# A change to a kernel

A Trainium2 kernel in raw Bass. Each change is traced through the code before it is run; then its result is given, and at the end why.

## The inputs

From the reference program:

~~~python
D_MODEL = 1024
BATCH = 1
SEQ = 256
DEPTH = 1
HEAD_DIM = 64
N_DIFF_HEADS = D_MODEL // 2 // (2 * HEAD_DIM)
DIFF_WIDTH = N_DIFF_HEADS * 2 * HEAD_DIM
N_DIL_HEADS = D_MODEL // 2 // HEAD_DIM
DIL_WIDTH = N_DIL_HEADS * HEAD_DIM
MIX_WIDTH = DIFF_WIDTH + DIL_WIDTH
DIL_PATTERNS = ((128, 1), (512, 4), (2048, 16))
N_BUCKETS = 32
REL_MAX_DIST = 1024
Q_BLOCK = 128
N_EXPERTS = 16
EC_K = 2
D_FF = 256 * ((8 * D_MODEL // 3 + 255) // 256)
NORM_EPS = 1e-6
SUBLN_EPS = 1e-5
NEG = -1e30
DEPTH_2 = 2
GRID_W = 64
CTX_LEN = 256
N_MIXERS = 3
ROPE_THETA = 10000.0
LN_EPS = 1e-5
RMS_EPS = 1e-6
D_FF_2 = 4 * D_MODEL
MLA_HEADS = 8
MLA_Q_RANK = 512
MLA_KV_RANK = 256
MLA_NOPE = 128
MLA_ROPE = 64
MLA_V = 128
NA_HEADS = 16
NA_HEAD_DIM = D_MODEL // NA_HEADS
NA_WIN_ROWS = 8
NA_WIN_COLS = 16
GQA_HEAD_DIM = 128
GQA_Q_HEADS = D_MODEL // GQA_HEAD_DIM
GQA_KV_HEADS = GQA_Q_HEADS // 4
GQA_GROUP = GQA_Q_HEADS // GQA_KV_HEADS
_drawn_inputs = setup_inputs
def setup_inputs(seed=0):
    out = dict(first_inputs(seed))
    for name, value in second_inputs(seed + 1).items():
        if name != "x":
            out[name + "_2"] = value
    return out
def setup_inputs(seed=0):
    import zlib
    import numpy as np
    out = dict(_drawn_inputs(seed))
    spreads = {}
    factors = {'lam_q1': 3.134,
     'lam_q2': 8.0,
     'subln_g': 4.225,
     'norm2_g': 3.586,
     'norm_f_g': 2.85,
     'mla_q_norm_2': 8.0,
     'mla_kv_norm_2': 8.0,
     'na_b_qkv_2': 8.0,
     'na_rpb_2': 8.0}
    for name, (base, spread) in spreads.items():
        noise = np.random.default_rng([zlib.crc32(name.encode()), seed]).standard_normal(out[name].shape)
        drawn = base * np.exp(spread * noise) if base else spread * noise
        out[name] = __import__('jax').numpy.asarray(drawn.astype(out[name].dtype))
    for name, factor in factors.items():
        out[name] = (out[name] * factor).astype(out[name].dtype)
    return out
~~~

## The kernel

This version passes the check below. Parts that the changes do not touch are left out, as marked.

~~~python
from contextlib import ExitStack
import numpy as np
import concourse.bass as bass
from concourse import mybir
F32 = mybir.dt.float32
ALU = mybir.AluOpType
ACT = mybir.ActivationFunctionType
AX = mybir.AxisListType
P = 128
D = 1024
KC = D // P
S = 256
NT = S // P
HD = 64
DIFF_HEADS, DIL_HEADS = 4, 8
HALF_W = D // 2
N_IN = 3 * D
# ... lines 18 to 29 left out
SLOTS, SLOT = 8, 3072
# ... lines 31 to 36 left out
V_ADA, V_N1, V_N2, V_C, V_SUB, V_QN, V_KVN, V_BQKV, V_LN, V_NF, V_ALL = 0, 96, 104, 112, 128, 129, 133, 135, 159, 223, 231
# ... lines 38 to 64 left out
        self.sem, self.names, self.done = sem, list(names), 0
# ... lines 66 to 73 left out
        self.sem, self.n = sem, 0
# ... lines 75 to 77 left out
class Job:
    def __init__(self, mms, evac, on, last_of=()):
        self.mms, self.evac, self.on, self.last_of = mms, evac, on, last_of
def build(nc, A):
    ctx = ExitStack()
    with nc.Block(no_gpsimd_drain=True) as block, ctx:
        def sem(name):
            return ctx.enter_context(nc.semaphore(name))
        def sb(name, shape, on=None):
            return (on or ctx).enter_context(nc.sbuf_tensor(name, [P] + list(shape), F32))
        ps = ctx.enter_context(nc.psum_tensor("ps", [P, 8, 512], F32))
        ring = sb("ring", [SLOTS, SLOT])
# ... lines 90 to 96 left out
        kTc = sb("kTc", [KC, S])
        kpeTc = sb("kpeTc", [S])
        vac = sb("vac", [NT, D])
# ... lines 100 to 103 left out
        slot_loaded = [sem(f"slot{i}_loaded") for i in range(SLOTS)]
        job_done = Count(sem("job_done"))
        job_act = Count(sem("job_act_evac"))
        job_dve = Count(sem("job_dve_evac"))
# ... lines 108 to 119 left out
        combined = Count(sem("mlp_combined"))
# ... lines 121 to 129 left out
        def plan(src, cols):
            n = len(pieces)
            pieces.append((src, cols))
            loads[n % SLOTS] += 1
            arrival[n] = 16 * loads[n % SLOTS]
            return n
        class Loop:
# ... lines 137 to 146 left out
            def arrived(self, pe, m, i):
                pe.wait_ge(slot_loaded[(self.n0 + i) % SLOTS], m * (16 * len(self.srcs) // SLOTS) + arrival[self.n0 + i])
# ... lines 149 to 156 left out
            def feed(self, sp):
                assert fed[0] == self.n0 + SLOTS, (fed[0], self.n0)
                n = len(self.srcs)
                def load(m, i, after, turn):
                    s, value, per = self.used[after]
                    src, cols = self.srcs[i](m)
                    dst = slot(self.n0 + i, cols)
                    if len(src.shape) == 3:
                        dst = dst.rearrange("p (k f) -> p k f", k=src.shape[1])
                    sp.wait_ge(s, turn * per + value)
                    sp.dma_start(dst, src).then_inc(slot_loaded[(self.n0 + i) % SLOTS], 16)
                with sp.Fori(0, self.turns - 1) as m:
                    for i in range(SLOTS, n):
                        load(m, i, i - SLOTS, m)
                    for i in range(SLOTS):
                        load(m + 1, i, n - SLOTS + i, m)
                for i in range(SLOTS, n):
                    load(self.turns - 1, i, i - SLOTS, self.turns - 1)
                fed[0] = self.n0 + n * self.turns
        def slot(n, cols):
            return ring[:, n % SLOTS, 0:cols]
        def feed(sp, limit=None):
            while fed[0] < len(pieces) and (limit is None or fed[0] < limit):
                n = fed[0]
                if pieces[n] is None or (n >= SLOTS and n - SLOTS not in released):
                    return
                if n >= SLOTS:
                    sp.wait_ge(*released[n - SLOTS])
                src, cols = pieces[n]
                dst = slot(n, cols)
                if len(src.shape) == 3:
                    dst = dst.rearrange("p (k f) -> p k f", k=src.shape[1])
                sp.dma_start(dst, src).then_inc(slot_loaded[n % SLOTS], 16)
                fed[0] += 1
        def arrived(pe, n):
            pe.wait_ge(slot_loaded[n % SLOTS], arrival[n])
        class Run:
# ... lines 194 to 202 left out
            def out_of(self, eng, i):
                j = self.jobs[i]
                s = job_act if j.on == "act" else job_dve
                eng.wait_ge(s.sem, self.first[j.on] + self.pos[i])
            def finished(self, eng):
                for on, s in (("act", job_act), ("dve", job_dve)):
                    if self.count[on]:
                        eng.wait_ge(s.sem, self.first[on] + self.count[on])
# ... lines 211 to 229 left out
            def ev(self, eng, on, lo=0, hi=None):
                for i, j in list(enumerate(self.jobs))[lo:hi]:
                    if j.on == on:
                        eng.wait_ge(job_done.sem, self.base + i + 1)
                        s = job_act if on == "act" else job_dve
                        j.evac(ps[:, self.banks[i % len(self.banks)], :]).then_inc(s.sem, 1)
        class Pass(Run):
# ... lines 237 to 239 left out
            def part(self, i):
# ... lines 241 to 263 left out
            def ev(self, eng, on):
                for i, j in enumerate(self.jobs):
                    if j.on == on:
                        eng.wait_ge(job_done.sem, self.base + (i // self.per + 1) * self.per)
                        j.evac(self.part(i)).then_inc((job_act if on == "act" else job_dve).sem, 1)
        class Turned(Pass):
# ... lines 270 to 288 left out
            def pe(self, pe, normed):
                for t in range(NT):
                    normed(pe, t)
                    for c in range(KC):
                        last = nc.tensor.transpose(self.part(c)[:, t * P:t * P + P], self.y[:, t, c * P:(c + 1) * P], ident)
                        if t == NT - 1:
                            last.then_inc(job_done.sem, 1)
            def pe_together(self, pe):
                for c in range(KC):
                    for t in range(NT):
                        last = nc.tensor.transpose(self.part(c)[:, t * P:t * P + P], self.y[:, t, c * P:(c + 1) * P], ident)
                    last.then_inc(job_done.sem, 1)
        class TurnedProducts:
            def __init__(self, name, ids, run_t, hT, T, sums, parts, out):
                self.ids, self.run_t, self.T, self.sums, self.parts, self.out = ids, run_t, T, sums, parts, out
                self.turned_sums, self.weight_sums, self.done, self.combined, self.stored = \
                    (sem(f"{name}_{n}") for n in ("turned_sums", "weight_sums", "products_done", "combined", "stored"))
# ... lines 306 to 312 left out
            def pe(self, pe, rows_free):
                H, T, run_t = self.H, self.T, self.run_t
                for g in range(len(self.ids)):
# ... lines 316 to 318 left out
                    if g >= 4:
                        pe.wait_ge(self.combined, g - 3)
# ... lines 321 to 341 left out
            def act(self, act):
                for g in range(len(self.ids)):
                    act.wait_ge(self.combined, g + 1)
                    for f in range(2):
                        last = self.out(g, f, self.parts[:, 2 * f:2 * f + 2, :])
                    last.then_inc(self.stored, 1)
            def add_weights(self, dve, g):
                arrived(dve, self.ids[g])
                if g >= 2:
                    dve.wait_ge(self.done, g - 1)
                W, sums = self.weights(g)
                nc.vector.tensor_tensor(sums[1], W["21"], W["22"], ALU.add)
                link(dve, nc.vector.tensor_tensor(sums[3], W["11"], W["21"], ALU.subtract))
                nc.vector.tensor_tensor(sums[2], sums[1], W["11"], ALU.subtract).then_inc(self.weight_sums, 1)
                dve.wait_ge(self.weight_sums, 2 * g + 1)
                nc.vector.tensor_tensor(sums[4], W["12"], sums[2], ALU.subtract).then_inc(self.weight_sums, 1)
            def turn_sums(self, dve):
                H, T, run_t = self.H, self.T, self.run_t
                for c in range(4):
                    run_t.out_of(dve, c)
                nc.vector.tensor_tensor(T[1], H["12"], H["11"], ALU.subtract).then_inc(self.turned_sums, 1)
                run_t.finished(dve)
                nc.vector.tensor_tensor(T[3], H["22"], H["12"], ALU.subtract).then_inc(self.turned_sums, 1)
                dve.wait_ge(self.turned_sums, 2)
                nc.vector.tensor_tensor(T[2], H["22"], T[1], ALU.subtract).then_inc(self.turned_sums, 1)
                dve.wait_ge(self.turned_sums, 3)
                nc.vector.tensor_tensor(T[4], H["21"], T[2], ALU.subtract).then_inc(self.turned_sums, 1)
            def combine(self, dve, g):
                parts = self.parts
                bank = 2 * (g % 4)
                b0, b1 = ps[:, bank, :], ps[:, bank + 1, :]
                def two(y):
                    return y.rearrange("p (i s) -> p i s", i=2)
                def both(y):
                    return y.rearrange("p (i s) -> p i s", i=1).to_broadcast([P, 2, P])
                dve.wait_ge(self.done, g + 1)
                if g >= 1:
                    dve.wait_ge(self.stored, g)
                link(dve, nc.vector.tensor_copy(parts[:, 7, :], b0[:, 0:P]))
                link(dve, nc.vector.tensor_tensor(parts[:, 0:7:6, :], two(b0[:, P:3 * P]), both(parts[:, 7, :]), ALU.add))
                link(dve, nc.vector.tensor_tensor(parts[:, 5, :], parts[:, 6, :], b0[:, 3 * P:4 * P], ALU.add))
                link(dve, nc.vector.tensor_tensor(parts[:, 3:5, :], parts[:, 5:7, :], both(b1[:, 0:P]), ALU.add))
                nc.vector.tensor_tensor(parts[:, 1:3, :], parts[:, 4:6, :], two(b1[:, P:3 * P]), ALU.add)\
                  .then_inc(self.combined, 1)
# ... lines 386 to 394 left out
        def to_act(out, scale=1.0, bias=0.0, cols=None):
            return lambda bank: nc.scalar.activation(out, bank if cols is None else bank[:, 0:cols],
                                                     ACT.Identity, bias=bias, scale=scale)
        def to_dve(out, scale=None, bias=None, cols=None):
# ... lines 399 to 408 left out
        def turn(i, out, scale=None, bias=None, cols=None):
            if i % 2 == 0:
                return to_act(out, 1.0 if scale is None else scale, 0.0 if bias is None else bias, cols), "act"
            return to_dve(out, scale, bias, cols), "dve"
        def transposes(n, src, dst, scale=None, bias=None):
            jobs = []
            for c in range(n):
                mms = [((P, t * P, t * P + P), src(t, c), ident, True, True, True, None) for t in range(NT)]
                ev, on = turn(c, dst(c), scale and scale(c), bias and bias(c), S)
                jobs.append(Job(mms, ev, on))
            return jobs
        def vc(i):
            return vcol[:, i:i + 1]
        class Attention:
# ... lines 423 to 430 left out
            def finished(self, eng):
                eng.wait_ge(out_done.sem, self.b["o"] + len(self.units))
            def pe(self, pe):
                for _ in self.pe_units(pe):
                    pass
# ... lines 436 to 478 left out
            def act(self, act):
                for _ in self.act_units(act):
                    pass
# ... lines 482 to 498 left out
            def dve_units(self, dve, own, tally):
# ... lines 500 to 507 left out
                def results(u):
# ... lines 509 to 511 left out
                    for t in range(unit["nt"]):
                        out = unit["out"](t)
                        o = 256 * (u % 2) + t * P
                        part = ps[:, self.bank + 3, o:o + out.shape[1]]
# ... lines 516 to 546 left out
        class PairAttention:
            PROBS, TURNS = 3, 3
# ... lines 549 to 554 left out
            def finished(self, eng):
                eng.wait_ge(self.out, len(self.pairs))
# ... lines 557 to 604 left out
            def act(self, act):
                for u in range(len(self.units) + 1):
                    if u < len(self.units):
                        for b in range(2):
                            probs = self.probs[:, u % self.PROBS, b, :]
                            act.wait_ge(self.top, 2 * u + b + 1)
                            if u >= 4:
                                act.wait_ge(self.inverse, 2 * (u - 4) + b + 1)
                            nc.scalar.activation(probs, probs, ACT.Exp, bias=self.column(0, u, b), scale=-1.0,
                                                 accum_out=self.column(1, u, b)).then_inc(self.exped, 1)
                    if u >= 1:
                        for b in range(2):
                            self.copy(act, u - 1, b).then_inc(self.copied, 1)
            def dve(self, dve):
                for u in range(len(self.units) + 1):
                    if u < len(self.units):
# ... lines 621 to 627 left out
                        for b in range(2):
                            probs = self.probs[:, u % self.PROBS, b, :]
# ... lines 630 to 632 left out
                            nc.vector.tensor_scalar(probs, probs, self.column(2, u, b), None, ALU.mult).then_inc(self.scaled, 1)
# ... lines 634 to 639 left out
        class HeadPairs:
            PROBS, TURNS = 3, 2
# ... lines 642 to 647 left out
            def finished(self, eng):
                eng.wait_ge(self.out, self.pairs)
# ... lines 650 to 690 left out
            def act(self, act):
                for u in range(len(self.units) + 1):
# ... lines 693 to 702 left out
                    if u >= 1:
                        j, t = divmod(u - 1, NT)
                        for b in range(2):
# ... lines 706 to 709 left out
                            nc.scalar.activation(self.probsT[j % 2][:, b, :, t * P:t * P + P],
                                                 ps[:, 4 + i % self.TURNS, :].rearrange("p (c q) -> p c q", c=4),
                                                 ACT.Identity).then_inc(self.copied, 1)
            def dve(self, dve):
# ... lines 714 to 723 left out
                for u in range(n):
                    tops(u)
                    for b in range(2):
                        probs = self.probs[:, u % self.PROBS, b, :]
# ... lines 728 to 730 left out
                        nc.vector.tensor_scalar(probs, probs, self.column(2, u, b), None, ALU.mult).then_inc(self.scaled, 1)
# ... lines 732 to 734 left out
        class FirstAttention:
# ... lines 736 to 744 left out
            def finished(self, eng):
                eng.wait_ge(self.out, len(self.units))
# ... lines 747 to 789 left out
            def act(self, act, between):
                n = len(self.units)
                for u in range(n + 1):
                    if u < n:
                        for b in range(2):
                            for t in range(NT):
                                probs = self.probs[u % 3][:, b, t * S:t * S + S]
# ... lines 797 to 801 left out
                    if u >= 1:
                        for b, i in enumerate(self.turns[u - 1]):
# ... lines 804 to 806 left out
                            nc.scalar.activation(self.probsT[(u - 1) % 2][:, b, :, :].rearrange("p c q -> p (c q)"),
                                                 ps[:, 2 + i % 2, :], ACT.Identity).then_inc(self.copied, 1)
                    between(act, u)
            def dve(self, dve):
                n = len(self.units)
                for u in range(n + 1):
# ... lines 813 to 820 left out
                    for b in range(2):
                        for t in range(NT):
                            nc.vector.tensor_tensor_reduce(self.probs[u % 3][:, b, t * S:t * S + S], ps[:, b, t * S:t * S + S],
# ... lines 824 to 831 left out
                    for b in range(2):
                        for t in range(NT):
                            part = self.probs[u % 3][:, b, t * S:t * S + S]
                            inv = self.columns(2, u, 2 * b + t, 1)
                            if b and unit["lam"] is not None:
                                whole = self.probs[u % 3][:, 0, t * S:t * S + S]
                                dve.wait_ge(self.scaled, 4 * u + t + 1)
                                last = nc.vector.scalar_tensor_tensor(whole, part, inv, whole, ALU.mult, ALU.add)
                            else:
                                last = nc.vector.tensor_scalar(part, part, inv, None, ALU.mult)
# ... lines 842 to 852 left out
        def view(tile, a, b):
            return tile[:, :, :].rearrange("p k s -> p (k s)")[:, 0:a * b].rearrange("p (a b) -> p a b", a=a)
        def rms_names(n):
            return [f"sq{i}" for i in range(n)] + ["sd"]
        def rms_act(act, acts, dves, srcs, junk, at):
            for i, src in enumerate(srcs):
# ... lines 859 to 926 left out
        def plan_ada(layer, lo, hi):
            for i in range(lo, hi):
                half, k = divmod(i, KC)
                ada_ids[layer].append(plan(ada_w[layer, k * P:(k + 1) * P, half * N_IN:(half + 1) * N_IN], N_IN))
        def ada_piece(pe, layer, i, base, bank0, first=0, last_k=KC - 1):
# ... lines 932 to 934 left out
            for b in range(8):
                j = b % 4
                last = nc.tensor.matmul(ps[32 * j:32 * j + 32, bank0 + b // 4, 0:ADA_W], scp[:, k, :],
                                        slot(n, N_IN)[:, ADA_W * b:ADA_W * b + ADA_W], start=(k == first), stop=(k == last_k))
            last.then_inc(ada_done.sem, 1)
            released[n] = (ada_done.sem, base + i + 1)
        def ada_jobs(layer, half, rows):
            jobs = []
            for b in range(2):
                chunk = 24 * half + 12 * b
                mms = [((P, P * c, P * c + P), rows[:, b, P * c:P * c + P], ident, True, True, True, None) for c in range(3)]
                def ev(bank, chunk=chunk):
                    src = bank[:, 0:ADA_W].rearrange("p (c j s) -> p j c s", c=3, j=4)[:, :, :, 0:2]
                    dst = modc[:, layer, chunk:chunk + 12, :].rearrange("p (j c) s -> p j c s", c=3)
                    add = vcol[:, V_ADA + 48 * layer + chunk:V_ADA + 48 * layer + chunk + 12]\
                        .rearrange("p (j c o) -> p j c o", c=3, o=1).to_broadcast([P, 4, 3, 2])
                    return nc.vector.tensor_tensor(dst, src, add, ALU.add)
                jobs.append(Job(mms, ev, "dve"))
            return jobs
# ... lines 954 to 960 stand in the diff
            where = {}
            for lo in range(0, KC, rows):
                hi = min(lo + rows, KC)
                n = plan(w[:, lo:hi, :], (hi - lo) * D)
# ... lines 965 to 971 left out
        def sq_at(where, k, lo, hi):
            n, r = where[k]
            return slot(n, SLOT)[:, r * D + lo:r * D + hi]
        rows_loaded = sem("rows_loaded")
        later_loaded = sem("later_rows_loaded")
# ... lines 977 to 983 stand in the diff
        table_ready = sem("bias_table_turned")
        half0_out = sem("ada_half0_out")
# ... lines 986 to 989 left out
        hT = sb("hT", [KC, S], first)
        early = ExitStack()
        qkT = sb("qkT", [16, S], early)
        vv = sb("vv", [NT, D], early)
        window = sb("window", [12, WIN], early)
        probs = sb("probs", [2, 512], early)
        probsT = sb("probsT", [2, 512], early)
        parts = sb("table_parts", [2, 512], early)
        vrow = view(kTc, 4, 512)[:, 3, 0:2 * P].rearrange("p (a b) -> p a b", a=2)
# ... lines 999 to 1001 left out
        lamv = probsT[:, 0, 0:4 * HD].rearrange("p (a d) -> p a d", a=4)
        junk = view(probs, 1, D)[:, 0, :]
        a1 = Steps(sem("p1_act"), ["sq0", "sd", "h1", "silu", "lam"])
        v1 = Steps(sem("p1_dve"), ["zeros", "var", "inv", "h0", "cols", "lamsum", "scp"])
        t1 = sem("p1_table_stored")
        win_loaded = sem("window_loaded")
        cjobs = [Job([((P, 0, P), vrow[:, 0, :], ident, True, True, True, None)], to_dve(vcol[:, 0:P], cols=P), "dve"),
                 Job([((P, 0, V_ALL - P), vrow[0:V_ALL - P, 1, :], ident[0:V_ALL - P, 0:V_ALL - P], True, True, True, None)],
                     to_dve(vcol[:, P:V_ALL], cols=V_ALL - P), "dve")]
        tjobs = [Job([((12, 0, REL), rel_b[0:32, :], hot[0:32, 0:REL], True, True, False, None)],
                     lambda bank: nc.vector.tensor_tensor(plog[0:12, 0:REL], bank[0:12, 0:REL], plog[0:12, 0:REL], ALU.add),
# ... lines 1013 to 1042 stand in the diff
            pe.wait_ge(rows_loaded, 16 * 6)
            run_v.pe(pe)
            run_v.finished(pe)
            pe.wait_ge(table_loaded, 16 * 3)
# ... lines 1047 to 1066 stand in the diff
                sp.dma_start(x[:, t, :], x_dram[:, t, :]).then_inc(x_loaded[t], 16)
            sp.wait_ge(rows_loaded, 16 * 6)
            feed(sp, SLOTS)
            sp.dma_start(cx[:, :, :], A["ctx_2"].rearrange("b (t p) d -> p (b t) d", p=P)).then_inc(cx_loaded, 16)
            run_b.finished(sp)
            sp.dma_start(table_dram, plog[0:12, :]).then_inc(t1, 16)
# ... lines 1073 to 1078 stand in the diff
            feed(sp)
        @block.scalar
        def _(act):
# ... lines 1082 to 1084 left out
            rows = [("ada_b_2", V_ADA, 96), ("norm1_g", V_N1, 8), ("norm2_g", V_N2, 8), ("c_2", V_C, 8),
# ... lines 1086 to 1104 left out
            nc.scalar.activation(h[:, 1, :], x[:, 1, :], ACT.Identity, scale=small[:, 1:2]).then_inc(a1.sem, a1("h1"))
            run_h.ev(act, "act")
            load_rows(rows[5:], later_loaded)
            for i, name in enumerate(("lam_q1", "lam_k1", "lam_q2", "lam_k2")):
                load(lamv[:, i, :], A[name].partition_broadcast(P), lam_loaded)
            act.dma_start(w_r[:, :, :], A["w_router"].rearrange("l (k p) e -> p (l k) e", p=P)).then_inc(wr_loaded, 16)
            act.wait_ge(v1.sem, v1.at("cols"))
            nc.scalar.activation(small[:, 44:60], vcol[:, V_C:V_C + 16], ACT.Exp, scale=-1.0)\
# ... lines 1113 to 1119 stand in the diff
            nc.vector.memset(zeros[:, :], 0.0).then_inc(v1.sem, v1("zeros"))
            nc.vector.memset(scp[:, :, :], 0.0)
            dve.wait_ge(x_loaded[1], 16)
# ... lines 1123 to 1129 left out
            nc.vector.reciprocal(small[:, 0:NT], small[:, 0:NT]).then_inc(v1.sem, v1("inv"))
            dve.wait_ge(v1.sem, v1.at("inv"))
            nc.vector.tensor_scalar(h[:, 0, :], x[:, 0, :], small[:, 0:1], None, ALU.mult).then_inc(v1.sem, v1("h0"))
# ... lines 1133 to 1139 stand in the diff
            nc.vector.reduce_sum(small[:, 4:6], lam4[:, :, 0, :], AX.X).then_inc(v1.sem, v1("lamsum"))
            dve.wait_ge(a1.sem, a1.at("silu"))
            link(dve, nc.vector.tensor_scalar(small[:, 44:60], small[:, 44:60], 1.0, None, ALU.add))
            link(dve, nc.vector.reciprocal(small[:, 44:60], small[:, 44:60]))
            dve.wait_ge(v1.sem, v1.at("cols"))
            nc.vector.tensor_tensor(scp[:, :, 0:2], vcol[:, V_C:V_C + 16].rearrange("p (s k) -> p k s", s=2),
                                    small[:, 44:60].rearrange("p (s k) -> p k s", s=2), ALU.mult)\
              .then_inc(v1.sem, v1("scp"))
# ... lines 1148 to 1154 stand in the diff
        units = []
        for hh in range(DIFF_HEADS + DIL_HEADS // 2):
            diff = hh < DIFF_HEADS
# ... lines 1158 to 1167 left out
            def evac(bank, hh=hh, diff=diff):
                if diff:
                    return nc.vector.tensor_copy(mix[:, :, P * hh:P * hh + P], bank.rearrange("p (t f) -> p t f", t=NT))
                return nc.vector.tensor_copy(hT[:, hh, :], bank)
            units.append({"qk": qk, "lam": small[:, 60:61] if diff else None, "table": table, "values": values, "evac": evac})
        ada_base = ada_done.take(16)
        ada1_base = ada_done.take(2 * KC)
        rows0 = view(vac, 4, ADA_W)
        def row_out(row, bank, eng):
            src = ps[:, bank, 0:ADA_W]
            return nc.scalar.activation(row, src, ACT.Identity) if eng == "act" else nc.vector.tensor_copy(row, src)
# ... lines 1179 to 1186 left out
                row_out(rows0[:, 1, :], 7, "act").then_inc(half0_out, 1)
        probs1 = [probs[:, :, :]] + [view(kTc, 4, 512)[:, 2 * n:2 * n + 2, :] for n in range(2)]
        probsT1 = [probsT[:, :, :].rearrange("p b (c q) -> p b c q", c=2), parts[:, 0:2, :].rearrange("p b (c q) -> p b c q", c=2)]
# ... lines 1190 to 1196 stand in the diff
        def _(sp):
            feed(sp)
        @block.scalar
# ... lines 1200 to 1225 left out
        def plan_mla(ids, *names):
            for name in names:
                if name == "o":
                    ids["o"] = plan_square(A["mla_w_o_2"].rearrange("l (k p) f -> p (l k) f", p=P))
                elif name in ("o0", "o1", "o2"):
# ... lines 1231 to 1233 left out
                    n = plan(w[:, lo:hi, :], (hi - lo) * D)
                    ids.setdefault("o", {}).update({k: (n, k - lo) for k in range(lo, hi)})
                else:
                    ids[name] = [plan(*src) for src in mla_sources()[name]]
# ... lines 1238 to 1250 left out
        def plan_expert(e):
            for i in range(PIECES):
                if e == 0 and i < EARLY:
                    continue
                moe_ids[e, i] = plan(*moe_piece(e, i))
                plan_mla(ids_c, *CTX_AFTER.get((e, i), ()))
                for after, which in ((KEYS_AFTER, 1), (VALUES_AFTER, 2)):
                    if (e, i) in after:
                        name = after[e, i]
                        r = int(name[2])
                        ids_c[name] = plan(A["na_w_qkv_2"][0, 2 * r * P:2 * (r + 1) * P, D * which:D * (which + 1)]
# ... lines 1262 to 1265 left out
        for d in range(2):
            for i in range(PIECES):
                pair_at[d, i] = len(pair_srcs)
                pair_srcs.append(lambda m, d=d, i=i: moe_piece(m * 2 + (LEAD + d), i))
                if i in MLP_AFTER:
                    w, g = MLP_AFTER[i]
                    pair_at[d, "mlp", i] = len(pair_srcs)
                    pair_srcs.append(lambda m, w=w, g=2 * d + g: mlp_piece(0, w, m * 4 + g))
# ... lines 1274 to 1282 left out
        def plan_mlp(layer):
            return {(w, g): plan(*mlp_piece(layer, w, g)) for w in (1, 2) for g in range(GROUPS)}
# ... lines 1285 to 1287 left out
        id_qk = [plan(w_qkv[0, :, 2 * g * P:2 * (g + 1) * P].rearrange("(k p) f -> p k f", p=P), KC * 2 * P) for g in range(KC)]
        id_nv = [plan(w_qkv[0, 2 * i * P:2 * (i + 1) * P, 2 * D:3 * D].rearrange("(k p) f -> p k f", p=P), 2 * D)
# ... lines 1290 to 1312 left out
        sq = view(kTc, 4, 512)[:, 0:2, :]
# ... lines 1314 to 1318 left out
        junk = view(kTc, 2, D)[:, 1, :]
# ... lines 1320 to 1323 left out
        v2 = Steps(sem("p2_dve"), ["row3", "subvar", "sub", "mod", "wr", "var0", "h0", "var1", "h1", "lmax0", "lmax1", "aff",
                                   "slot", "sel0"])
        picked_done = sem("first_rows_picked")
        run_ada = Run(ada_jobs(0, 0, rows0[:, 0:2, :]) + ada_jobs(0, 1, rows0[:, 2:4, :]), (0, 1, 6, 7))
        run_m = Run(transposes(DIFF_HEADS, lambda t, c: mix[:, t, c * P:(c + 1) * P], lambda c: hT[:, c, :],
                               scale=lambda c: scol[:, c:c + 1]), (0, 1))
        def out_jobs():
            jobs = []
            for t in range(NT):
                for half in range(2):
                    mms = [((P, 0, 512), hT[:, k, t * P:(t + 1) * P], sq_at(id_out, k, 512 * half, 512 * half + 512),
                            k == 0, k == KC - 1, False, id_out[k][0]) for k in range(KC)]
                    part = x[:, t, 512 * half:512 * half + 512]
                    jobs.append(Job(mms, lambda bank, part=part: nc.vector.tensor_tensor(part, bank, part, ALU.add),
# ... lines 1338 to 1346 left out
                    def ev(bank, b=b, dst=dst):
                        src = bank.rearrange("p (c s) -> p c s", c=4)
                        return nc.vector.tensor_copy(dst, src) if b else nc.scalar.activation(dst, src, ACT.Identity)
# ... lines 1350 to 1385 left out
        def _(pe):
# ... lines 1387 to 1414 left out
            pe.wait_ge(v2.sem, v2.at("slot"))
# ... lines 1416 to 1431 left out
        def _(act):
# ... lines 1433 to 1467 left out
            nc.scalar.activation(picked[:, :], ps[:, 4, 0:2 * P], ACT.Identity).then_inc(a2.sem, a2("picked"))
            run_g.ev(act, "act")
        @block.vector
        def _(dve):
# ... lines 1472 to 1489 left out
            for i in (1, 4):
                part = modc[:, 0, 8 * i:8 * i + 8, :]
# ... lines 1492 to 1537 left out
            nc.vector.tensor_scalar(work[0:16, :], affT[0:16, :], -1.0, None, ALU.add).then_inc(v2.sem, v2("slot"))
# ... lines 1539 to 1545 left out
        def one_plus(dve, i):
            part = modc[:, 1, 8 * i:8 * i + 8, :]
# ... lines 1548 to 1550 left out
        def modulated(layer, which, s, dst, off=0):
            y = streams[s]
            return transposes(KC, lambda t, c: y[:, t, c * P:(c + 1) * P], lambda c: dst[:, c, off:off + S],
                              scale=lambda c: mod(layer, which + 1, c, s), bias=lambda c: mod(layer, which, c, s))
        def gate_jobs(layer, which, s, gB, on=None):
# ... lines 1556 to 1578 left out
        def square_jobs(oT, where, s, gB):
            jobs = []
            for t in range(NT):
                for half in range(2):
                    mms = [((P, 0, 512), oT[:, k, t * P:(t + 1) * P], sq_at(where, k, 512 * half, 512 * half + 512),
                            k == 0, k == KC - 1, False, where[k][0]) for k in range(KC)]
                    part = streams[s][:, t, 512 * half:512 * half + 512]
# ... lines 1586 to 1589 left out
        class LatentAttention:
            def __init__(self, s, ids, buf, banks):
                self.s, self.buf = s, buf
                name = f"mla{s}"
                hT, qT, cq, ckv, kpe, cqT, ckvT, qpe, qpeT = (buf[k] for k in
# ... lines 1595 to 1612 left out
                queries_turned = transposes(4, lambda t, c: cq[:, t, c * P:(c + 1) * P], lambda c: cqT[:, c, :],
                                            scale=lambda c: vc(V_QN + c))
                latents_turned = transposes(2, lambda t, c: ckv[:, t, c * P:(c + 1) * P], lambda c: ckvT[:, c, :],
                                            scale=lambda c: vc(V_KVN + c)) \
# ... lines 1617 to 1782 left out
            def tokens_dve(self, dve):
                cq, ckv, kpe, a, v = self.buf["cq"], self.buf["ckv"], self.buf["kpe"], self.a, self.v
                def invert(i, width, squares, var, root):
                    dve.wait_ge(a.sem, a.at(squares))
                    part = small[:, i:i + 2]
                    nc.vector.tensor_scalar(part, part, 1.0 / width, 1e-6, ALU.mult, ALU.add).then_inc(v.sem, v(var))
# ... lines 1789 to 1842 left out
        buf = {"hT": hT, "qT": sb("c_qT", [KC, S], ex), "qpe": sb("c_qpe", [NT, 512], ex), "qpeT": sb("c_qpeT", [4, S], ex)}
# ... lines 1844 to 1872 left out
        jobs = []
# ... lines 1874 to 1879 left out
        jobs = []
        for t in range(NT):
            for half in range(2):
                mms = [((P, 0, 512), buf["hT"][:, k, t * P:(t + 1) * P], ctx_w("nv", k, 512 * half, 512), k == 0, k == KC - 1,
                        False, ids_c[f"nv{k // 2}"]) for k in range(KC)]
                def ev(bank, t=t, half=half):
                    part = slice(512 * half, 512 * half + 512)
                    return nc.vector.tensor_tensor(cx[:, t, part], bank, vbc[:, part], ALU.add)
# ... lines 1888 to 1963 left out
        def expert_act(act, e, beside=None):
            act.wait_ge(moe_used, e * PIECES + 2 * KC)
            nc.scalar.activation(eg[:, 0:512], ps[:, 0, :], ACT.Tanh, scale=0.5).then_inc(e_exp, 1)
            nc.scalar.activation(eg[:, 512:768], ps[:, REST, 0:256], ACT.Tanh, scale=0.5).then_inc(e_exp, 1)
            act.wait_ge(e_tr, e + 1)
            nc.scalar.activation(hgT[:, 0:512], ps[:, 3, :], ACT.Identity, scale=0.5).then_inc(e_trA, 1)
# ... lines 1970 to 1972 left out
            nc.scalar.activation(ye[:, 0:512], ps[:, UP, :], ACT.Identity).then_inc(e_yA, 1)
        def expert_dve(dve, e, beside=None):
            for n, (lo, hi, gate, up) in enumerate(((0, 512, ps[:, GATE, :], ps[:, UP, :]),
                                                    (512, 768, ps[:, REST, 0:256], ps[:, REST, 256:512]))):
                part = eg[:, lo:hi]
                dve.wait_ge(e_exp, e * 2 + (n + 1))
                nc.vector.scalar_tensor_tensor(part, part, 1.0, gate, ALU.add, ALU.mult).then_inc(e_own, 1)
                dve.wait_ge(e_own, e * 2 + (n + 1))
                nc.vector.tensor_tensor(part, up, part, ALU.mult).then_inc(e_h, 1)
# ... lines 1982 to 2129 left out
        def _(act):
            nc.scalar.activation(small[:, 63:64], zeros[:, 0:1], ACT.Identity).then_inc(e_sc, 1)
# ... lines 2132 to 2258 left out
        def mixer_end(name, layer, s, att, o, oT, where, before=None, beside=None, lnb_free=None):
# ... lines 2260 to 2315 left out
        def mlp(name, layer, s, ids, banks_free, input_normed, prefetch=None, beside=None, tail=None, finish=None, mixed=None):
            FAST = GROUPS - LATE
            st = ExitStack()
            hT = sb(f"{name}_hT", [KC, S], st)
# ... lines 2320 to 2373 left out
            def _(pe):
                if beside:
# ... lines 2376 to 2378 left out
                    pe.wait_ge(beside.rows_out, 1)
                else:
                    run_t.pe(pe, input_normed)
                def first(g):
# ... lines 2383 to 2385 left out
                    if g >= 4:
                        pe.wait_ge(combined.sem, cb + g - 3)
# ... lines 2388 to 2415 left out
                def product(n, g):
# ... lines 2417 to 2419 left out
                    if g == 0:
                        pe.wait_ge(combined.sem, cb + GROUPS - 3 + BANK[n] // 2)
# ... lines 2422 to 2486 left out
            def _(dve):
                def add_weights(g):
                    arrived(dve, ids[1, g])
                    if g >= 2:
                        dve.wait_ge(first_done.sem, fb + g - 1)
                    W, sums = weights(g)
                    nc.vector.tensor_tensor(sums[1], W["21"], W["22"], ALU.add)
                    link(dve, nc.vector.tensor_tensor(sums[3], W["11"], W["21"], ALU.subtract))
                    nc.vector.tensor_tensor(sums[2], sums[1], W["11"], ALU.subtract).then_inc(weight_sums.sem, 1)
                    dve.wait_ge(weight_sums.sem, wsb + 2 * g + 1)
                    nc.vector.tensor_tensor(sums[4], W["12"], sums[2], ALU.subtract).then_inc(weight_sums.sem, 1)
# ... lines 2498 to 2516 left out
                def combine(g):
                    bank = 2 * (g % 4)
                    b0, b1 = ps[:, bank, :], ps[:, bank + 1, :]
                    def two(y):
                        return y.rearrange("p (i s) -> p i s", i=2)
                    def both(y):
                        return y.rearrange("p (i s) -> p i s", i=1).to_broadcast([P, 2, P])
                    dve.wait_ge(first_done.sem, fb + g + 1)
                    link(dve, nc.vector.tensor_copy(parts[:, 7, :], b0[:, 0:P]))
                    link(dve, nc.vector.tensor_tensor(parts[:, 0:7:6, :], two(b0[:, P:3 * P]), both(parts[:, 7, :]), ALU.add))
                    link(dve, nc.vector.tensor_tensor(parts[:, 5, :], parts[:, 6, :], b0[:, 3 * P:4 * P], ALU.add))
                    link(dve, nc.vector.tensor_tensor(parts[:, 3:5, :], parts[:, 5:7, :], both(b1[:, 0:P]), ALU.add))
                    nc.vector.tensor_tensor(parts[:, 1:3, :], parts[:, 4:6, :], two(b1[:, P:3 * P]), ALU.add)\
                      .then_inc(combined.sem, 1)
                    dve.wait_ge(combined.sem, cb + g + 1)
                    c = parts[:, 0:4, :].rearrange("p i s -> p (i s)")
                    nc.vector.scalar_tensor_tensor(h1(g).rearrange("p f s -> p (f s)"), c, 0.0, c, ALU.max, ALU.mult)\
                      .then_inc(square_done.sem, 1)
                def join():
                    def flat(i):
                        return tokens[:, i, :, :].rearrange("p k f -> p (k f)")
                    C = view(hT, 4, 512)
# ... lines 2539 to 2547 left out
                    for t in range(NT):
                        for half in range(2):
                            part, gate = C[:, 2 * t + half, :], gB[:, 512 * half:512 * half + 512]
# ... lines 2551 to 2646 left out
            def act(self, act):
                act.wait_ge(ada_done.sem, ada1_base + SPLIT)
                row_out(self.rows[:, 0, :], 0, "act")
                row_out(self.rows[:, 1, :], 1, "act").then_inc(self.rows_out, 1)
# ... lines 2651 to 2715 left out
        jobs = []
# ... lines 2717 to 2721 left out
                def ev(bank, t=t, half=half):
                    return nc.vector.tensor_tensor(va(t)[:, 512 * half:512 * half + 512], bank,
                                                   vb[:, 512 * half:512 * half + 512], ALU.add)
# ... lines 2725 to 2728 left out
        def _(pe):
# ... lines 2730 to 2733 left out
            pe.wait_ge(run_qk.combined, 6)
            run_v.pe(pe)
            pe.wait_ge(run_qk.combined, 7)
# ... lines 2737 to 2741 left out
        def _(act):
# ... lines 2743 to 2746 left out
            act.wait_ge(run_qk.stored, KC)
# ... lines 2748 to 2763 left out
        probs = naw[:, :, :].rearrange("p h f -> p (h f)")[:, 0:3072].rearrange("p (u b k) -> p u b k", u=3, b=2)
# ... lines 2765 to 2780 left out
        def _(pe):
            run_v.finished(pe)
            run_a.finished(pe)
            pe.wait_ge(run_qk.stored, KC)
# ... lines 2785 to 2805 left out
        stored = sem("stored")
# ... lines 2807 to 2824 left out
        def _(sp):
            out_dram = A["out"].rearrange("b (t p) d -> p (b t) d", p=P)
            for i, (t, lo, hi) in enumerate((t, lo, hi) for t in range(NT) for lo, hi in OUT_PARTS[t]):
                sp.wait_ge(out_ready, i + 1)
                sp.dma_start(out_dram[:, t, lo:hi], x[:, t, lo:hi]).then_inc(stored, 16)
            sp.wait_ge(stored, 48)
# ... lines 2831 to 2851 left out
~~~

## The check

Each version is built for the chip and then run in the instruction-level simulator with its race detector on. The run must end, and the outputs must be finite and agree with the reference within bounds. A version can fail by a data race, a semaphore race, a deadlock, NaN or inf, wrong values, a read of memory that it has not written, or a refusal by the build. The simulator fills memory that was never written with NaN and refuses most reads of bytes that still belong to an earlier tile. The race detector takes semaphore waits and drains, with what follows from them, as order. Queue order serves between TensorE's matmuls and transposes, except in the row-tile case below; on another engine it does not order a compute instruction's write after an earlier compute instruction's read, whatever the distance. It also counts as data races, when nothing orders them, two engines on one PSUM bank and 32-partition quadrant, reads included; two matmuls from different row tiles of one tiling mode into one bank and quadrant; and two Pool instructions in which different Q7 cores both read or both write the same 16 partitions, the cores being counted from each operand's start partition. A wait on an engine's compute instruction covers its earlier compute instructions. Most reads of SBUF or PSUM bytes last written under another tensor's name are refused, padding included.

## Change 1, to the kernel above

~~~diff
--- before.py
+++ after.py
@@ -954,7 +954,11 @@
         def mod(layer, which, c, stream):
             return modc[:, layer, which * KC + c, stream:stream + 1]
         w_in = A["w_in"]
-        id_in = [plan(w_in[0, k * P:(k + 1) * P, :], N_IN) for k in range(KC)]
+        in_rows = w_in[0].rearrange("(k p) f -> p k f", p=P)
+        id_in = [plan(in_rows[:, :, lo + 2 * P * i:lo + 2 * P * i + 2 * P], KC * 2 * P)
+                 for lo in (0, 512, 1536, 2048) for i in range(2)]
+        id_inv = {(i, n): plan(in_rows[:, 4 * i:4 * i + 4, lo:lo + 512], 2 * D)
+                  for i in range(2) for n, lo in enumerate((1024, 2560))}
         plan_ada(0, 0, 2 * KC)
         w_out = A["w_out"].rearrange("l (k p) f -> l p k f", p=P)
         def plan_square(w, rows=3):
@@ -977,7 +981,6 @@
         table_loaded = sem("bias_parts_loaded")
         lam_loaded = sem("lambda_loaded")
         x_loaded = [sem(f"x{t}_loaded") for t in range(NT)]
-        w_in_used = sem("w_in_used")
         cx_loaded = sem("ctx_loaded")
         wr_loaded = sem("w_router_loaded")
         w_r = sb("w_r", [KC, N_EXPERTS])
@@ -1013,30 +1016,31 @@
                      "dve")]
         run_v = Run(cjobs[0:1])
         run_b = Run(tjobs, (4,))
-        run_h = Run(transposes(KC, lambda t, c: h[:, t, c * P:(c + 1) * P], lambda c: hT[:, c, :],
-                               scale=lambda c: vc(V_N1 + c)))
-        def projections():
-            jobs = []
-            cols = [0, 512, 1536, 2048]
-            for n in range(16):
-                lo = cols[n // 4] + (n % 4) * P
-                mms = [((P, 0, S), slot(id_in[k], N_IN)[:, lo:lo + P], hT[:, k, :], k == 0, k == KC - 1, False, id_in[k])
-                       for k in range(KC)]
-                ev, on = turn(n // 2, qkT[:, n, :], HD ** -0.5 if n // 4 in (0, 2) else None)
-                jobs.append(Job(mms, ev, on))
-            return jobs
+        run_h = Turned(h, lambda c: hT[:, c, :], lambda c: vc(V_N1 + c), lambda c: None, (0, 1, 7, 6))
+        def in_sums(i, g):
+            if i == 4:
+                return view(kTc, 4, 512)[:, g % 2, :].rearrange("p (k s) -> p k s", k=4)
+            at = KC * 2 * P + 512 * (i - 1)
+            return ring[:, id_in[g] % SLOTS, at:at + 512].rearrange("p (k s) -> p k s", k=4)
+        def in_out(g, f, part):
+            n = 2 * g + f
+            return nc.scalar.activation(qkT[:, n, :].rearrange("p (i s) -> p i s", i=2), part, ACT.Identity,
+                                        scale=HD ** -0.5 if n // 4 in (0, 2) else 1.0)
+        turned_h = view(vac, 16, P).rearrange("p (i k) f -> p i k f", i=4)
+        run_in = TurnedProducts("w_in", id_in, run_h, hT, {i + 1: turned_h[:, i, :, :] for i in range(4)}, in_sums,
+                                view(probs, 8, P), in_out)
         def value_jobs():
             jobs = []
-            for n, lo in enumerate((1024, 2560)):
+            for n in range(2):
                 for t in range(NT):
-                    mms = [((P, 0, 512), hT[:, k, t * P:(t + 1) * P], slot(id_in[k], N_IN)[:, lo:lo + 512],
-                            k == 0, k == KC - 1, False, id_in[k]) for k in range(KC)]
+                    mms = [((P, 0, 512), hT[:, k, t * P:(t + 1) * P],
+                            slot(id_inv[k // 4, n], 2 * D)[:, 512 * (k % 4):512 * (k % 4) + 512],
+                            k == 0, k == KC - 1, False, id_inv[k // 4, n]) for k in range(KC)]
                     ev, on = turn(t, vv[:, t, 512 * n:512 * n + 512])
-                    jobs.append(Job(mms, ev, on))
+                    jobs.append(Job(mms, ev, on, [id_inv[i, n] for i in range(2)] if t else ()))
             return jobs
-        run_p = Pass(projections(), (0, 1, 2, 3, 4, 5, 6, 7), 2)
         run_v2 = Run(cjobs[1:2], (5,))
-        run_pv = Pass(value_jobs(), (0, 1, 2, 3), 1, w_in_used)
+        run_pv = Run(value_jobs(), (0, 1, 2, 3))
         x_dram = A["x"].rearrange("b (t p) d -> p (b t) d", p=P)
         @block.tensor
         def _(pe):
@@ -1047,20 +1051,14 @@
             run_b.pe(pe)
             pe.wait_ge(v1.sem, v1.at("h0"))
             pe.wait_ge(a1.sem, a1.at("h1"))
-            run_h.pe(pe)
-            run_h.finished(pe)
-            run_b.finished(pe)
-            run_p.pe(pe)
-            def free(pe, i):
-                run_p.out_of(pe, 2 * i)
-                run_p.out_of(pe, 2 * i + 1)
-            def beside(k):
-                if k == 1:
-                    for n in (8, 9, 10, 11):
-                        run_p.out_of(pe, n)
-                    pe.wait_ge(later_loaded, 16 * 9)
-                    run_v2.pe(pe)
-            run_pv.pe(pe, free, beside)
+            run_h.pe_together(pe)
+            run_in.pe(pe, run_b.finished)
+            pe.wait_ge(run_in.combined, 6)
+            run_pv.pe(pe, hi=1)
+            pe.wait_ge(run_in.combined, 7)
+            pe.wait_ge(later_loaded, 16 * 9)
+            run_v2.pe(pe)
+            run_pv.pe(pe, lo=1)
         @block.sync
         def _(sp):
             for t in range(NT):
@@ -1073,6 +1071,7 @@
             sp.wait_ge(t1, 16)
             src = bass.AP(tensor=table_dram.tensor, offset=table_dram.offset, ap=[[0, P], [1, 12 * 512]])
             sp.dma_start(table_rows, src).then_inc(t1, 16)
+            feed(sp, SLOTS + 4)
             sp.wait_ge(t1, 32)
             src = bass.AP(tensor=table_rows.tensor, offset=table_rows.offset + P - 1, ap=[[12 * 512 - 1, P], [512, 12], [1, WIN]])
             sp.dma_start(window[:, :, :], src).then_inc(win_loaded, 16)
@@ -1113,7 +1112,7 @@
               .then_inc(a1.sem, a1("silu"))
             act.wait_ge(v1.sem, v1.at("lamsum"))
             nc.scalar.activation(small[:, 4:6], small[:, 4:6], ACT.Exp).then_inc(a1.sem, a1("lam"))
-            run_p.ev(act, "act")
+            run_in.act(act)
             run_pv.ev(act, "act")
         @block.vector
         def _(dve):
@@ -1133,7 +1132,11 @@
             run_v.finished(dve)
             nc.vector.memset(small[:, 61:62], 0.0).then_inc(v1.sem, v1("cols"))
             run_b.ev(dve, "dve")
+            run_in.add_weights(dve, 0)
             run_h.ev(dve, "dve")
+            run_in.turn_sums(dve)
+            run_in.add_weights(dve, 1)
+            run_in.combine(dve, 0)
             dve.wait_ge(lam_loaded, 16 * 4)
             lam4 = lamv[:, :, :].rearrange("p (a b) d -> p a b d", a=2)
             link(dve, nc.vector.tensor_tensor(lam4[:, :, 0, :], lam4[:, :, 0, :], lam4[:, :, 1, :], ALU.mult))
@@ -1148,7 +1151,10 @@
             dve.wait_ge(a1.sem, a1.at("lam"))
             link(dve, nc.vector.tensor_tensor(small[:, 60:61], small[:, 5:6], small[:, 4:5], ALU.subtract))
             link(dve, nc.vector.tensor_scalar(small[:, 60:61], small[:, 60:61], -0.2, None, ALU.add))
-            run_p.ev(dve, "dve")
+            for g in range(1, KC):
+                if g + 1 < KC:
+                    run_in.add_weights(dve, g + 1)
+                run_in.combine(dve, g)
             run_v2.ev(dve, "dve")
             run_pv.ev(dve, "dve")
         mix = h
@@ -1190,7 +1196,7 @@
         att1 = FirstAttention(units, probs1, probsT1, fill)
         @block.tensor
         def _(pe):
-            run_p.finished(pe)
+            pe.wait_ge(run_in.stored, KC)
             run_pv.finished(pe)
             att1.pe(pe)
         @block.sync
~~~

### Trace

1. The diff, hunk by hunk.
 - `id_in`: eight pieces of `KC*2*P` columns; `id_inv`: four pieces of `2*D`.
 - `w_in_used` is removed.
 - `run_h` becomes `Turned` on banks (0, 1, 7, 6). `run_in` is a `TurnedProducts` with sums in `ring`/`kTc`, turned sums in `vac`, parts in `probs`, output to `qkT`. `run_pv` becomes a plain `Run` on banks 0 to 3.
 - PE: `run_in.pe`, `run_pv.pe(pe, hi=1)`, `run_v2.pe(pe)`, `run_pv.pe(pe, lo=1)`.
 - SP: `feed(sp, SLOTS + 4)` before the window DMA.
 - ACT: `run_in.act`. DVE: add_weights, turn_sums and combine.
 - The next tensor block waits for `run_in.stored` at KC.

2. Pieces and slots. `KC * 2 * P` is 2048 of the 3072 columns in a slot. `id_in` takes pieces 0 to 7. The `id_inv` comprehension runs i outside and n inside, so (0,0), (0,1), (1,0), (1,1) are pieces 8 to 11 in slots 0 to 3. The column starts 0, 512, 1536, 2048, two pieces of 256 each, give qkT chunks n = 2g+f = 0 to 15. That matches the removed `cols[n // 4] + (n % 4) * P`, and the scale test `n // 4 in (0, 2)` is unchanged.

3. Do the sums fit? For i = 1 the ring range is 2048:2560 and for i = 2 it is 2560:3072, exactly the end. For i = 3 it would be 3072:3584, past the slot. Which indices `weights(g)` passes to this callback is in left-out lines 306 to 312. The printed order leaves W["21"] free after the `link`, so sums[2] could stand there, and a remapping is also possible. No verdict can rest on this; it remains a risk of a build refusal. i = 4 uses kTc rows 0 and 1 by g parity, clear of `vrow` in row 3, and `dve.wait_ge(self.done, g - 1)` frees each parity before reuse.

4. Can the SP queue lock? `feed(sp, SLOTS + 4)` needs the releases of pieces 0 to 3, the products of g = 0 to 3. Those need the weight sums, for which DVE runs combine(0) and combine(1) and ACT stores g = 0. ACT reaches `run_in.act` after `lamsum`, which DVE gives after combine(0); combine(0) has no `stored` wait. Nothing in that chain waits for the window DMA behind the feed, so no cycle appears in the printed lines.

5. PSUM banks of the value products. `run_in` uses banks 2*(g % 4) and the next one. `combined` at 6 means g = 0 to 5 are read, so bank 0 (last used by g = 4) is free for `run_pv` job 0. `combined` at 7 covers g = 6 on banks 4 and 5, so bank 5 is free for the transpose of `run_v2`. Jobs 1 to 3 use banks 1 to 3, last used by g = 4 and 5. These bank handovers close.

6. Release of the value pieces. Jobs run n = 0: t = 0, 1, then n = 1: t = 0, 1. The `last_of` list is given when t is 1, naming `id_inv[0, n]` and `id_inv[1, n]`, after both token halves have used them. Nothing wrong in that order.

7. Do the `job_done` counts still match the PE order? `Run.ev` waits `eng.wait_ge(job_done.sem, self.base + i + 1)`: each run owns contiguous numbers. The assignment of `base` is in left-out lines. `job_done` is a `Count`, and `ada_base = ada_done.take(16)` shows such ranges being reserved when the work is laid out. On that reading, `run_v2 = Run(cjobs[1:2], (5,))` is constructed first and, with B jobs counted before, takes number B+1. `run_pv` then takes B+2 to B+5.

8. The PE increments now come as follows:
 - `run_pv` job 0 moves the semaphore from B to B+1;
 - the `run_v2` transpose moves it to B+2;
 - `run_pv` jobs 1, 2 and 3 move it to B+3, B+4 and B+5.

 ACT, for value job 0, waits for B+2, one later than needed and therefore safe. DVE, for value job 1, waits for B+3, exact. The last DVE job, i = 3, waits for B+5, exact. But DVE in `run_v2.ev` waits for B+1, which job 0's increment meets.

9. Does something else hold DVE back? Its lines before are `run_in.combine(dve, 7)`, which waits for product 7 and `stored` 7, and then `run_v2.ev(dve, "dve")`. PE issues product 7 before value job 0, and the transpose only after `pe.wait_ge(run_in.combined, 7)` and `pe.wait_ge(later_loaded, 16 * 9)`. Neither wait makes DVE wait for the transpose. DVE may finish combine(7), see B+1 from job 0 and read `ps[:, 5, :]` into `vcol[:, P:V_ALL]` while the transpose has not written or is writing. The PSUM page of the Trainium skill says a TensorE write against a VectorE read of one bank and quadrant raises a collision and returns wrong data.

10. Did the removed code close this? Formerly `run_v2.pe(pe)` was called from `beside(k)` at k == 1, inside a `Pass` over eight k pieces, so no value job could have reached its last k. The transpose incremented first and B+1 was its own. Splitting the plain `Run` into hi=1 and lo=1 around it reverses that order.

11. Could a base taken when `pe` is traced rescue it? If `run_pv` took B on its first call, its job 2 would wait for B+3, which job 1's increment meets, and ACT would read bank 2 unordered with the matmuls of job 2. Contiguous numbering in PE call order fails there as well.

12. Could the detector call this a semaphore race instead? Both increments come from TensorE, and the tensor engine page states that MATMULs complete in program order, so the count itself is ordered. What lacks order is the transpose's write of bank 5 against the DVE copy.

13. Weighing. The `run_v2` evacuation is ordered after the wrong TensorE instruction on every schedule, since no printed wait covers the transpose. The undecided i = 3 range could only add an earlier build refusal. The forecast is a data race on PSUM bank 5 between the transpose and the VectorE copy.

Verdict before the run: it fails with a data race (chance of passing: 6 in 100).

### Result

The version failed with a data race.

~~~text
PsumBankConflict: PSUM bank conflict (core 0): DVE READ(ps) and the earlier PE WRITE(ps) both use PSUM bank 5, partitions 0-31, and nothing orders them: the earlier instruction is PE instruction #251 and engine DVE is only synchronized with PE instructions through #250.
Prior Instruction I-353 :  PE Matmult wait:S[later_rows_loaded]>=144 out=[dt.float32@ps_set+2560:[[4096, 128], [1, 103]]] in=[dt.float32@cst_set:[[800, 103], [1, 103]], dt.float32@kTc_set+1664:[[2048, 103], [1, 128]]] start_tensor_calc=True stop_tensor_calc=True is_transpose=True tile_size=(128, 128) tile_position=(0, 0)  update:S[job_done]++1
Current Instruction I-704 : DVE TensorCopy wait:S[job_done]>=11 out=[dt.float32@vcol_set+128:[[232, 128], [1, 103]]] in=[dt.float32@ps_set+2560:[[4096, 128], [1, 103]]]  update:S[job_dve_evac]++1
~~~

## Trying a fix

Steps 7 to 9 found this: I-704 waits `job_done` >= 11, but the transpose I-353, PE #251, is the twelfth increment; value job 0 supplies the eleventh. `run_v2` must increment before `run_pv`. Moving the PE calls keeps all numbering; likely, renumbering would also shift `job_dve` positions.

~~~diff
--- before.py
+++ after.py
@@ -1054,10 +1054,8 @@
             run_h.pe_together(pe)
             run_in.pe(pe, run_b.finished)
-            pe.wait_ge(run_in.combined, 6)
-            run_pv.pe(pe, hi=1)
             pe.wait_ge(run_in.combined, 7)
             pe.wait_ge(later_loaded, 16 * 9)
             run_v2.pe(pe)
-            run_pv.pe(pe, lo=1)
+            run_pv.pe(pe)
         @block.sync
         def _(sp):
~~~

The transpose becomes increment 11 and the value jobs become 12 to 15, as their evacuations expect. Waiting for `combined` at 7 also covers what bank 0 needed. `later_loaded` depends on DMAs that ACT issues before `run_in.act`, so no cycle appears. The evacuation uses bank 5, apart from banks 0 to 3. Faults hidden by this stop, in the reuse of `probs`, `vac` or `kTc`, remain the main risk. Chance of passing: 87 in 100.

The patched version passed the check.

The run confirms that with `run_v2.pe(pe)` first each evacuation waits for its own increment; the patched version was not run on a chip. The patch cures the fault, but orders value job 0 later than its bank requires: it now waits for `combined` at 7 and for `later_loaded`. The remark on `job_dve` positions rests on left-out lines. No other printed place shows the slip.

## Why change 1 failed

The deciding rule is that two engines on one PSUM bank and quadrant need an order between them; it comes from the check, and the Trainium skill's PSUM page agrees. A counting semaphore that TensorE's matmuls and transposes raise gives that order only if the awaited count includes the increment of the transpose or of a later one. Before the change, the call in `beside` at `k == 1` placed that increment ahead of the value jobs' increments. A chip would be harmed too: if the copy ran before the transpose, the `vcol` columns would get old bank contents.

The trace in hindsight. The forecast was right. Steps 8 and 9 decided it, and they hold.

Step 7 rested on left-out lines for the base; the printed wait confirms its numbering for `run_v2` and rules out the alternative of step 11. Step 10 also leaned on left-out lines for the order inside `Pass`.

Step 3's doubt about `sums` index 3 is settled for the build and the simulator: this version was built and ran to the race, and the patched version keeps `in_sums` and passes. The same passing run found no cycle behind `feed(sp, SLOTS + 4)`, as step 4 argued.

To carry over. When one counting semaphore serves several runs and their calls are reordered or split on the PE, number each increment in the new issue order and compare it with the number each evacuation waits for.
